# Re-mapping of the expert slot blocks onto partitions, with full-width row gathers and matching index, transpose and product layouts

A Trainium2 kernel in raw Bass, reviewed for correctness before it was run.

## The reference

~~~python
import math
import jax, jax.numpy as jnp
from jax import lax
import numpy as np
D_MODEL = 1024
BATCH = 1
SEQ = 512
DEPTH = 1
GRID_W = 64
HEAD_DIM = 64
ATTN_WIDTH = D_MODEL // 2
N_ATTN_HEADS = ATTN_WIDTH // HEAD_DIM
N_KV_HEADS = N_ATTN_HEADS // 4
KV_WIDTH = N_KV_HEADS * HEAD_DIM
SSM_WIDTH = D_MODEL // 2
SSM_HEAD_DIM = 64
SSM_HEADS = SSM_WIDTH // SSM_HEAD_DIM
SSM_GROUPS = 2
SSM_STATE = 128
SSM_CHUNK = 128
CONV_K = 5
XBC_WIDTH = SSM_WIDTH + 2 * SSM_GROUPS * SSM_STATE
D_MIX = ATTN_WIDTH + SSM_WIDTH
IN_SPLITS = (ATTN_WIDTH,
             ATTN_WIDTH + KV_WIDTH,
             ATTN_WIDTH + 2 * KV_WIDTH,
             ATTN_WIDTH + 2 * KV_WIDTH + SSM_WIDTH,
             ATTN_WIDTH + 2 * KV_WIDTH + SSM_WIDTH + XBC_WIDTH)
IN_WIDTH = IN_SPLITS[-1] + 2 * SSM_HEADS
Q_BLOCK = 128
ROPE_THETA = 10000.0
ROPE_AXIS_DIM = HEAD_DIM // 2
N_EXPERTS = 32
TOP_K = 4
D_EXPERT = D_MODEL
SWIGLU_LIMIT = 7.0
SWIGLU_ALPHA = 1.702
MOE_BLOCK = 128
EPS = 1e-6
kernel_name = "hymba_ssd_axial_gqa_moe_encoder"
def rms_norm(x, gain):
    xf = x.astype(jnp.float32)
    y = xf * lax.rsqrt(jnp.mean(xf * xf, axis=-1, keepdims=True) + EPS)
    return (y * gain.astype(jnp.float32)).astype(x.dtype)
def axial_rope_tables(seq_len):
    rows = seq_len // GRID_W
    row = jnp.repeat(jnp.arange(rows, dtype=jnp.float32), GRID_W)
    col = jnp.tile(jnp.arange(GRID_W, dtype=jnp.float32), rows)
    inv_freq = ROPE_THETA ** (-jnp.arange(0, ROPE_AXIS_DIM, 2, dtype=jnp.float32) / ROPE_AXIS_DIM)
    ang_r = row[:, None] * inv_freq
    ang_c = col[:, None] * inv_freq
    return jnp.cos(ang_r), jnp.sin(ang_r), jnp.cos(ang_c), jnp.sin(ang_c)
def rope_1d(x, cos, sin):
    x1, x2 = jnp.split(x, 2, axis=-1)
    c = cos[:, None, :].astype(x.dtype)
    s = sin[:, None, :].astype(x.dtype)
    return jnp.concatenate([x1 * c - x2 * s, x2 * c + x1 * s], axis=-1)
def axial_rope(x, tables):
    cr, sr, cc, sc = tables
    return jnp.concatenate([rope_1d(x[..., :ROPE_AXIS_DIM], cr, sr),
                            rope_1d(x[..., ROPE_AXIS_DIM:], cc, sc)], axis=-1)
def block_attention(q, k, v):
    b, l, h, d = q.shape
    g = h // N_KV_HEADS
    nb = l // Q_BLOCK
    scale = 1.0 / math.sqrt(d)
    qb = q.reshape(b, nb, Q_BLOCK, N_KV_HEADS, g, d).transpose(1, 0, 2, 3, 4, 5)
    def one_block(qi):
        s = jnp.einsum('bqkgd,bskd->bkgqs', qi, k).astype(jnp.float32) * scale
        p = jax.nn.softmax(s, axis=-1).astype(v.dtype)
        return jnp.einsum('bkgqs,bskd->bqkgd', p, v)
    o = lax.map(one_block, qb)
    return o.transpose(1, 0, 2, 3, 4, 5).reshape(b, l, h * d)
def ssd_chunked(x, dt, a, bm, cm):
    b, l, h, p = x.shape
    n = bm.shape[-1]
    c = l // SSM_CHUNK
    x = x.reshape(b, c, SSM_CHUNK, h, p)
    dt = dt.reshape(b, c, SSM_CHUNK, h)
    bm = bm.reshape(b, c, SSM_CHUNK, h, n)
    cm = cm.reshape(b, c, SSM_CHUNK, h, n)
    a_cum = jnp.cumsum(jnp.moveaxis(dt * a, 2, -1), axis=-1)
    xdt = x * dt[..., None]
    seg = a_cum[..., :, None] - a_cum[..., None, :]
    tri = jnp.tril(jnp.ones((SSM_CHUNK, SSM_CHUNK), dtype=bool))
    decay = jnp.exp(jnp.where(tri, seg, -jnp.inf))
    cb = jnp.einsum('bcqhn,bcshn->bchqs', cm, bm)
    y_diag = jnp.einsum('bchqs,bcshp->bcqhp', cb * decay, xdt)
    decay_to_end = jnp.exp(a_cum[..., -1:] - a_cum)
    states = jnp.einsum('bcshn,bchs,bcshp->bchpn', bm, decay_to_end, xdt)
    chunk_decay = jnp.exp(a_cum[..., -1])
    def step(carry, inp):
        st, dec = inp
        return carry * dec[..., None, None] + st, carry
    init = jnp.zeros((b, h, p, n), jnp.float32)
    _, prev = lax.scan(step, init, (jnp.moveaxis(states, 1, 0), jnp.moveaxis(chunk_decay, 1, 0)))
    prev = jnp.moveaxis(prev, 0, 1)
    y_off = jnp.einsum('bcqhn,bchpn,bchq->bcqhp', cm, prev, jnp.exp(a_cum))
    return (y_diag + y_off).reshape(b, l, h, p)
def ssm_branch(z, xbc, dt_raw, conv_w, conv_b, dt_bias, a_log, d_skip, norm_gain):
    b, l, _ = xbc.shape
    f32 = jnp.float32
    xbc = lax.conv_general_dilated(xbc, conv_w[:, None, :].astype(xbc.dtype), window_strides=(1,),
                                   padding=[(CONV_K // 2, CONV_K // 2)],
                                   dimension_numbers=('NWC', 'WIO', 'NWC'),
                                   feature_group_count=XBC_WIDTH) + conv_b
    xbc = jax.nn.silu(xbc)
    xs, bm, cm = jnp.split(xbc, [SSM_WIDTH, SSM_WIDTH + SSM_GROUPS * SSM_STATE], axis=-1)
    rep = SSM_HEADS // SSM_GROUPS
    xs = xs.reshape(b, l, SSM_HEADS, SSM_HEAD_DIM).astype(f32)
    bm = jnp.repeat(bm.reshape(b, l, SSM_GROUPS, SSM_STATE).astype(f32), rep, axis=2)
    cm = jnp.repeat(cm.reshape(b, l, SSM_GROUPS, SSM_STATE).astype(f32), rep, axis=2)
    dt = jax.nn.softplus(dt_raw.astype(f32).reshape(b, l, 2, SSM_HEADS) + dt_bias.astype(f32))
    a = -jnp.exp(a_log.astype(f32))
    y_fwd = ssd_chunked(xs, dt[:, :, 0], a[0], bm, cm)
    flip = lambda t: jnp.flip(t, axis=1)
    y_bwd = flip(ssd_chunked(flip(xs), flip(dt[:, :, 1]), a[1], flip(bm), flip(cm)))
    y = y_fwd + y_bwd + xs * d_skip.astype(f32)[:, None]
    y = y.reshape(b, l, SSM_WIDTH) * jax.nn.silu(z.astype(f32))
    y = rms_norm(y.reshape(b, l, SSM_GROUPS, SSM_WIDTH // SSM_GROUPS),
                 norm_gain.reshape(SSM_GROUPS, SSM_WIDTH // SSM_GROUPS))
    return y.reshape(b, l, SSM_WIDTH).astype(z.dtype)
def moe_ffn(h, w_router, b_router, w_gate, b_gate, w_up, b_up, w_down, b_down):
    b, l, d = h.shape
    t = h.reshape(-1, d)
    n_tok = t.shape[0]
    logits = (t @ w_router + b_router).astype(jnp.float32)
    top_val, top_idx = lax.top_k(logits, TOP_K)
    top_w = jax.nn.softmax(top_val, axis=-1)
    n_assign = n_tok * TOP_K
    flat_e = top_idx.reshape(-1)
    flat_tok = jnp.repeat(jnp.arange(n_tok, dtype=jnp.int32), TOP_K)
    flat_w = top_w.reshape(-1)
    counts = jnp.bincount(flat_e, length=N_EXPERTS)
    padded = (counts + MOE_BLOCK - 1) // MOE_BLOCK * MOE_BLOCK
    pad_end = jnp.cumsum(padded)
    pad_start = pad_end - padded
    start = jnp.cumsum(counts) - counts
    order = jnp.argsort(flat_e)
    sorted_e = flat_e[order]
    dest = pad_start[sorted_e] + jnp.arange(n_assign) - start[sorted_e]
    n_rows = n_assign + N_EXPERTS * MOE_BLOCK
    row_tok = jnp.zeros((n_rows,), jnp.int32).at[dest].set(flat_tok[order])
    row_w = jnp.zeros((n_rows,), jnp.float32).at[dest].set(flat_w[order])
    n_blocks = n_rows // MOE_BLOCK
    block_e = jnp.minimum(jnp.searchsorted(pad_end, jnp.arange(n_blocks) * MOE_BLOCK, side='right'),
                          N_EXPERTS - 1)
    xs = t[row_tok].reshape(n_blocks, MOE_BLOCK, d)
    def expert_block(args):
        xb, e = args
        g = xb @ w_gate[e] + b_gate[e]
        u = xb @ w_up[e] + b_up[e]
        g = jnp.minimum(g, SWIGLU_LIMIT)
        u = jnp.clip(u, -SWIGLU_LIMIT, SWIGLU_LIMIT)
        act = g * jax.nn.sigmoid(SWIGLU_ALPHA * g) * (u + 1.0)
        return act @ w_down[e] + b_down[e]
    ys = lax.map(expert_block, (xs, block_e)).reshape(n_rows, d)
    out = jnp.zeros_like(t).at[row_tok].add(ys * row_w[:, None].astype(t.dtype))
    return out.reshape(b, l, d)
def setup_inputs(seed: int = 0) -> dict:
    key = jax.random.key(seed)
    ks = jax.random.split(key, 24)
    f32 = jnp.float32
    nrm = lambda k, shape, s: jax.random.normal(k, shape, f32) * s
    gain = lambda k, shape: 1.0 + 0.02 * jax.random.normal(k, shape, f32)
    dt0 = jnp.exp(jax.random.uniform(ks[7], (DEPTH, 2, SSM_HEADS), f32) * (math.log(0.1) - math.log(0.001)) + math.log(0.001))
    return {
        "x": nrm(ks[0], (BATCH, SEQ, D_MODEL), 1.0),
        "norm_mix": gain(ks[1], (DEPTH, D_MODEL)),
        "w_in": nrm(ks[2], (DEPTH, D_MODEL, IN_WIDTH), D_MODEL ** -0.5),
        "q_norm": gain(ks[3], (DEPTH, HEAD_DIM)),
        "k_norm": gain(ks[4], (DEPTH, HEAD_DIM)),
        "conv_w": nrm(ks[5], (DEPTH, CONV_K, XBC_WIDTH), CONV_K ** -0.5),
        "conv_b": nrm(ks[6], (DEPTH, XBC_WIDTH), 0.02),
        "dt_bias": dt0 + jnp.log(-jnp.expm1(-dt0)),
        "a_log": jnp.log(jax.random.uniform(ks[8], (DEPTH, 2, SSM_HEADS), f32, 1.0, 16.0)),
        "d_skip": gain(ks[9], (DEPTH, SSM_HEADS)),
        "ssm_norm": gain(ks[10], (DEPTH, SSM_WIDTH)),
        "attn_norm": gain(ks[11], (DEPTH, ATTN_WIDTH)),
        "w_out": nrm(ks[12], (DEPTH, D_MIX, D_MODEL), D_MIX ** -0.5),
        "norm_ffn": gain(ks[13], (DEPTH, D_MODEL)),
        "w_router": nrm(ks[14], (DEPTH, D_MODEL, N_EXPERTS), D_MODEL ** -0.5),
        "b_router": nrm(ks[15], (DEPTH, N_EXPERTS), 0.01),
        "w_gate": nrm(ks[16], (DEPTH, N_EXPERTS, D_MODEL, D_EXPERT), D_MODEL ** -0.5),
        "b_gate": nrm(ks[17], (DEPTH, N_EXPERTS, D_EXPERT), 0.01),
        "w_up": nrm(ks[18], (DEPTH, N_EXPERTS, D_MODEL, D_EXPERT), D_MODEL ** -0.5),
        "b_up": nrm(ks[19], (DEPTH, N_EXPERTS, D_EXPERT), 0.01),
        "w_down": nrm(ks[20], (DEPTH, N_EXPERTS, D_EXPERT, D_MODEL), D_EXPERT ** -0.5),
        "b_down": nrm(ks[21], (DEPTH, N_EXPERTS, D_MODEL), 0.01),
    }
def reference(x, norm_mix, w_in, q_norm, k_norm, conv_w, conv_b, dt_bias, a_log, d_skip,
              ssm_norm, attn_norm, w_out, norm_ffn, w_router, b_router, w_gate, b_gate,
              w_up, b_up, w_down, b_down):
    b, l, _ = x.shape
    rope = axial_rope_tables(l)
    for i in range(DEPTH):
        hn = rms_norm(x, norm_mix[i])
        proj = hn @ w_in[i]
        q, k, v, z, xbc, dt_raw = jnp.split(proj, IN_SPLITS, axis=-1)
        q = axial_rope(rms_norm(q.reshape(b, l, N_ATTN_HEADS, HEAD_DIM), q_norm[i]), rope)
        k = axial_rope(rms_norm(k.reshape(b, l, N_KV_HEADS, HEAD_DIM), k_norm[i]), rope)
        v = v.reshape(b, l, N_KV_HEADS, HEAD_DIM)
        attn = rms_norm(block_attention(q, k, v), attn_norm[i])
        ssm = ssm_branch(z, xbc, dt_raw, conv_w[i], conv_b[i], dt_bias[i], a_log[i],
                         d_skip[i], ssm_norm[i])
        x = x + jnp.concatenate([attn, ssm], axis=-1) @ w_out[i]
        x = x + moe_ffn(rms_norm(x, norm_ffn[i]), w_router[i], b_router[i], w_gate[i], b_gate[i],
                        w_up[i], b_up[i], w_down[i], b_down[i])
    return x
_drawn_inputs = setup_inputs
def setup_inputs(seed=0):
    import zlib
    import numpy as np
    out = dict(_drawn_inputs(seed))
    spreads = {}
    factors = {'d_skip': 13.317, 'b_router': 2.782, 'b_gate': 8.0, 'b_up': 24.381, 'b_down': 8.0}
    for name, (base, spread) in spreads.items():
        noise = np.random.default_rng([zlib.crc32(name.encode()), seed]).standard_normal(out[name].shape)
        drawn = base * np.exp(spread * noise) if base else spread * noise
        out[name] = __import__('jax').numpy.asarray(drawn.astype(out[name].dtype))
    for name, factor in factors.items():
        out[name] = (out[name] * factor).astype(out[name].dtype)
    return out
~~~

## The kernel before

This version passed the check below.

Parts that the change does not touch are left out, as marked.

~~~python
import concourse.bass as bass
from concourse import mybir
from collections import namedtuple
from contextlib import ExitStack
import numpy as np
F32 = mybir.dt.float32
F32R = mybir.dt.float32r
I32 = mybir.dt.int32
U32 = mybir.dt.uint32
ALU = mybir.AluOpType
ACT = mybir.ActivationFunctionType
AX = mybir.AxisListType
P = 128
SEQ, DM = 512, 1024
NT = SEQ // P
KT = DM // P
HD = 64
NH, NKV = 8, 2
SH, SG, SN = 8, 2, 128
HPG = SH // SG
AW = NH * HD
KVW = NKV * HD
SW = SH * HD
GW = SW // SG
XBC = SW + 2 * SG * SN
CONV = 5
# ... lines 27 to 29 left out
INW = DT0 + 2 * SH
CT = XBC // P
NE, TOPK = 32, 4
DE = DM
EPS = 1e-6
LIMIT, ALPHA = 7.0, 1.702
GRID_W = 64
IW = 52
KP = 2
PIECES = KT // KP
NRING = 17
SLOT = 4096
NQ = 4
QW = DM // NQ
TOK = 32
MAX_GROUPS = 4
MAX_OVER = NE + SEQ * TOPK // P
GROUP = 16
FAR = 8192.0
RANK_GROUPS = [3, 3] + [5] * 2 + [4] * 3 + [3] * 7 + [2] * 15 + [1] * 3
FIXED = 2
PACE = 2.65
# ... lines 52 to 60 left out
RANK_AT = positions()
GROUPS_AT = [RANK_GROUPS[r] for r in RANK_AT]
# ... lines 63 to 71 left out
VISITS, AT = visits()
NV = len(VISITS)
OVER_TABLE = ("o", None, 0)
# ... lines 75 to 107 left out
TURNING = turning_uses()
UNITS = product_units()
STREAM = weight_stream()
SETS = 3
RING_AT = (0, 1, 12, 13, 16, 4, 5, 6, 2, 7, 8, 14, 15, 10, 11, 3, 9)
OVER_USES = [("d", 0), ("r", 0), ("x", 0), ("x", 1), ("a", 0), ("a", 1)]
C_LE, C_GE, C_GT, C_LT, C_ID, C_ONE, C_SLOT = (n * P for n in range(7))
C_REP = 7 * P
C_GM = C_REP + P
C_EPS = C_GM + MAX_GROUPS
C_ROW = C_EPS + 1
C_Q4 = C_ROW + 1
C_QB = C_Q4 + 1
C_RK = C_QB + 1
C_CAP = C_RK + 1
C_KCOL = C_CAP + 1
C_IOTA = C_KCOL + 1
C_TOK = C_IOTA + NE
C_FOLD = C_TOK + NT
C_COS = C_FOLD + 2 * SH
C_SIN = C_COS + NT * HD
C_END = C_SIN + NT * HD
def ranks_of_slots():
    out = np.zeros(P, int)
    for n in range(P):
        g, r = divmod(n, TOK)
        e, turn = r % 8, r // 8
        i = 4 * e + (2 * turn + turn // 2 + e // 4) % 4
        out[TOK * g + i] = n
    assert sorted(out) == list(range(P))
    return out
def constants():
    f = np.float32
    t, q = np.arange(P)[:, None], np.arange(P)[None, :]
    c = np.zeros((P, C_END), f)
    for at, m in ((C_LE, t <= q), (C_GE, t >= q), (C_GT, t > q), (C_LT, t < q), (C_ID, t == q)):
        c[:, at:at + P] = m
    c[:, C_ONE:C_ONE + P] = 1
    slot_rank = ranks_of_slots()
    c[:, C_SLOT:C_SLOT + P] = slot_rank
    c[:, C_IOTA:C_IOTA + NE] = q[:, 0:NE]
    half = HD // 2
    inv = (f(10000.0) ** (-np.arange(0, half, 2, dtype=f) / f(half))).astype(f)
    tok = np.arange(SEQ)
    ar = (tok // GRID_W).astype(f)[:, None] * inv
    ac = (tok % GRID_W).astype(f)[:, None] * inv
    cos = np.concatenate([np.cos(ar), np.cos(ar), np.cos(ac), np.cos(ac)], 1).astype(f)
    sin = np.concatenate([-np.sin(ar), np.sin(ar), -np.sin(ac), np.sin(ac)], 1).astype(f)
    c[:, C_COS:C_SIN] = cos.reshape(NT, P, HD).transpose(1, 0, 2).reshape(P, -1)
    c[:, C_SIN:C_END] = sin.reshape(NT, P, HD).transpose(1, 0, 2).reshape(P, -1)
    row = np.arange(P)
    c[:, C_REP:C_GM] = t % TOK == q % TOK
    c[:, C_GM:C_EPS] = t // TOK == np.arange(MAX_GROUPS)[None, :]
    c[:, C_EPS] = EPS
    c[:, C_ROW] = row
    c[:, C_Q4] = NQ * FAR + row // TOK
    c[:, C_QB] = row // TOK
    c[:, C_RK] = np.array(RANK_AT)[row % NE]
    c[:, C_CAP] = TOK * np.array(GROUPS_AT)[row % NE]
    first = np.maximum(FIXED - row, 0) * f(1 << 15) - row
    c[:, C_KCOL] = first
    c[:, C_TOK:C_FOLD] = np.arange(P)[:, None] + P * np.arange(NT) - FAR
    c[:, C_FOLD:C_COS] = t % 32 == 16 + q[:, 0:2 * SH]
    return c
def units():
    u = ["par"] + [f"xT{t}{h}" for t in range(NT) for h in "ab"]
    u += [f"xb{ch}" for ch in CHANNELS[:4]] + ["dt"]
    for n, ch in enumerate(CHANNELS[4:]):
# ... lines 176 to 205 left out
CHANNELS = (6, 7, 4, 5, 0, 1, 2, 3)
NPAIR = NT * NH // 2
PT, PV = 2, 3
YO, TS, OS = 2, 6, 8
RS, OP, TH, LG = 5, 8, 9, 10
STEPS = LG + 4 * (NT - 1) + 2
# ... lines 212 to 214 left out
def hybrid_layer(nc, d, out, hn):
    ctx = ExitStack()
    with ctx:
        def sem(name):
            return ctx.enter_context(nc.semaphore(name))
        big = ctx.enter_context(nc.sbuf_tensor("ring", [P, 8 * SLOT], F32))
        ring, rows = big[:, 0:6 * SLOT], big[:, 6 * SLOT:8 * SLOT]
        REST = 20440
        rest = ctx.enter_context(nc.sbuf_tensor("rest", [P, REST], F32))
        at = [0]
        def take(n):
            at[0] += n
            assert at[0] <= REST, at[0]
            return rest[:, at[0] - n:at[0]]
        def cut(ap, *sizes):
            names = "abcd"[:len(sizes)]
            return ap.rearrange(f"p ({' '.join(names)}) -> p {' '.join(names)}", **dict(zip(names, sizes)))
        const = take(C_END)
        c_le, c_ge, c_gt, c_lt, ident, ones, slot_rank = (const[:, n * P:(n + 1) * P] for n in range(7))
        cos_t = cut(const[:, C_COS:C_SIN], NT, HD)
        sin_t = cut(const[:, C_SIN:C_END], NT, HD)
        eps_c, row_c, tok_c = const[:, C_EPS:C_EPS + 1], const[:, C_ROW:C_ROW + 1], const[:, C_TOK:C_FOLD]
        one_c = ones[:, 0:1]
        fold_c = const[:, C_FOLD:C_COS]
        rep_c, gm_c = const[:, C_REP:C_GM], const[:, C_GM:C_EPS]
        iota = const[:, C_IOTA:C_IOTA + NE]
        q4_c, qb_c, rk_c, cap_c, kcol_c = (const[:, n:n + 1] for n in (C_Q4, C_QB, C_RK, C_CAP, C_KCOL))
        gains = take((NH + NKV) * HD)
        bias_w = rest[:, C_COS:C_END + (NH + NKV) * HD]
        dtb, alog, dsk = take(2 * SH), take(2 * SH), take(SH)
        brow = take(NE)
        NPAR = 8 + 8 + CONV * CT + 4 + 4 + 8
        pcol = take(NPAR)
        pc_mix, pc_cb, pc_cw = pcol[:, 0:8], pcol[:, 8:16], pcol[:, 16:16 + CONV * CT]
        pc_att, pc_ssm, pc_ffn = pcol[:, 56:60], pcol[:, 60:64], pcol[:, 64:72]
# ... lines 250 to 278 left out
        QKW = (NH + NKV) * HD
# ... lines 280 to 291 left out
        dtr, dta, dtv, da = (cut(dt_w[:, n * NT * 16:(n + 1) * NT * 16], NT, 16) for n in range(4))
        ex = cut(take(NT * 48), NT, 48)
        qss = take(10); qrs = take(10)
        nb = [take(2) for _ in range(2)]
        sums = cut(take(2 * NH), 2, NH)
        rsum = take(NH)
        nss = cut(take(3 * 8), 3, 8); nrs = cut(take(3 * 8), 3, 8)
        lg = cut(take(NT * NE), NT, NE)
        m8 = cut(take(NT * 8), NT, 8); ix8 = cut(take(NT * 8), NT, 8); ixf = cut(take(NT * 8), NT, 8)
        nmx = qss[:, 0:NT]; ws = cut(take(NT * TOPK), NT, TOPK); wsum = take(NT); wrec = take(NT)
        items_f = cut(take(2 * IW), 2, IW)
        expert_i, over_i = take(NE), take(IW)
        over_n = take(1)
        idx_g = [take(1) for _ in range(2)]
        pay = [cut(take(NT * 2), NT, 2) for _ in range(2)]
        dmask = [cut(take(MAX_GROUPS * 2), MAX_GROUPS, 2) for _ in range(2)]
        sidx = [take(MAX_GROUPS) for _ in range(8)]
        wv = [take(MAX_GROUPS) for _ in range(8)]
        bias_i = take(1)
        hT_b = [xc_w[:, n * DM:(n + 1) * DM] for n in range(2)]
        hrow = [xc_w[:, (2 + n) * DM:(3 + n) * DM] for n in range(2)]
        sg_b, sg_x = zs_w[:, 0:DM], dt_w
        yrow_b, gb = [qT_w[:, 0:DM], zs_w[:, DM:2 * DM]], kT_w
        aT_b = [br_w, qT_w[:, DM:2 * DM]]
        ub_b = [qk_w[:, n * DM:(n + 1) * DM] for n in range(2)]
        bias_x, hT_x = xpad_w[:, 0:3 * QW], xpad_w[:, 3 * QW:4 * QW]
        btab, onehot_x = bias_w[:, 0:3 * QW], bias_w[:, 3 * QW:3 * QW + NT * TOK]
        onehot = const[:, 0:NT * P]
        slots = [big[:, n * KP * DE:(n + 1) * KP * DE] for n in range(16)] + [xs_w]
        pieces = [cut(slots[n], KP, DE) for n in RING_AT]
        rt = qT_w.rearrange("p (a b) -> p a b", b=P)
        chosen, weighed = (rt[:, n:n + TOPK, :].rearrange("p k (t e) -> p t k e", t=NT) for n in (0, 11))
        msk = cut(rt[:, 4, :], NT, NE)
        cnt, nch, cume, cums = (rt[:, 7, n * NE:(n + 1) * NE] for n in range(4))
# ... lines 326 to 346 left out
        pair = [ctx.enter_context(nc.psum_tensor(f"pair{n}", [P, 1024], F32)) for n in range(4)]
        bank = [pair[n // 2][:, n % 2 * 512:n % 2 * 512 + 512] for n in range(8)]
        RINGB = 7
# ... lines 350 to 358 left out
        def freed(ins, u):
            ins.then_inc(psum_free[where[u][1]], 1)
        def wait_taken(eng, u):
            turn, b = where[u]
# ... lines 363 to 409 left out
        def bc(row, n=P):
            return row.partition_broadcast(n)
        def over(ap, k):
            return ap.unsqueeze(2).to_broadcast([P, ap.shape[1], k])
        def times(ap, k):
            return ap.unsqueeze(1).to_broadcast([P, k, ap.shape[1]])
        WEIGHTS = ("w_gate", "w_up", "w_down")
        def piece_source(m, e, r):
            return d[WEIGHTS[m]][0, e].rearrange("(r p k) n -> r p k n", p=P, k=KP)[r]
        BIASES = ("b_gate", "b_up", "b_down")
# ... lines 420 to 425 left out
        def visit(v):
            j, g, off = VISITS[v]
            turns = {(k, h): at_turn[k, v, h] for k, vv, h in TURNING if vv == v}
            return Visit(v, v % 2, j, g, off, v % 8, turns, {m: at_unit[m, v] for m in range(3)}, v // 2, scattered[v])
        visit_at = [[visit(v) for v in vs_] for vs_ in AT]
        every_visit = [vi for vs_ in visit_at for vi in vs_]
        def over_visit(q):
# ... lines 433 to 435 left out
                turns[u] = (3 * q + turn, bank_)
            for m in range(3):
                turn, set_ = divmod(len(UNITS) + m, SETS)
                units_[m] = (q + turn, set_)
            return Visit(q + NV, 0, None, MAX_GROUPS, None, 0, turns, units_, q + (NV + 1) // 2,
                         MAX_GROUPS * q + scattered[NV])
        def over_piece(q, i):
            turn, n = divmod(len(STREAM) + i, NRING)
            return q + turn, n
        def at_least(eng, sem_, n):
            if not (isinstance(n, int) and n <= 0):
                eng.wait_ge(sem_, n)
        def turn_bank(b):
            return bank[7 - b]
        def wait_turned(eng, use):
            turn, b = use
            eng.wait_ge(s_tfull[b], turn + 1)
            return turn_bank(b)
        def wait_turn_taken(eng, use):
            turn, b = use
            eng.wait_ge(s_tfree[b], turn + 1)
        def wait_unit(eng, unit):
            turn, n = unit
# ... lines 459 to 471 left out
        def before(vi, back):
            return every_visit[vi.n - back] if isinstance(vi.n, int) and vi.n >= back else None
        def turned_rows(vi):
            return hT_b[0] if vi.j is None else hT_x if vi.off else hT_b[vi.j % 2]
        def sg_rows(vi):
# ... lines 477 to 505 left out
        def _(sp):
            def load(n, e):
# ... lines 508 to 511 left out
                sp.dma_start(pieces[slot], piece_source(m, e, r)).then_inc(s_raw[slot], 16)
            sp.dma_start(const, d["const"]).then_inc(s_const, 16)
            for t in range(NT):
                sp.dma_start(xsb[:, t, :], x_d[t]).then_inc(s_x[t], 16)
            for n, (a, b) in enumerate(((XBC0, INW), (0, Z0), (Z0, XBC0))):
# ... lines 517 to 523 left out
                if n == 0:
                    for dst, src in ((dtb, d["dt_bias"][0].rearrange("a h -> (a h)")),
                                     (alog, d["a_log"][0].rearrange("a h -> (a h)")),
                                     (dsk, d["d_skip"][0]), (brow, d["b_router"][0]),
                                     (qk[:, 0:HD], d["q_norm"][0]), (qk[:, HD:2 * HD], d["k_norm"][0])):
                        sp.dma_start(dst, bc(src)).then_inc(s_rows, 16)
            wait_full(sp, f"z{NT - 1}")
            sp.dma_start(w_out_s, w_out_d[:, KT // 2:KT, :]).then_inc(s_wos, 16)
# ... lines 532 to 581 left out
            def over_loads(q):
                sp.wait_ge(s_done, q + 1)
                e = over_expert(sp, q)
                for m in range(3):
                    src = d[BIASES[m]][0, e]
                    for k in range(NQ):
                        sp.dma_start(bias_x[k * TOK:(k + 1) * TOK, m * QW:(m + 1) * QW],
                                     bc(src[k * QW:(k + 1) * QW], TOK)).then_inc(s_bover, 16)
                for m in range(3):
                    for r in range(PIECES):
# ... lines 592 to 596 left out
        def _(pool):
            wait_taken(pool, "par")
            pool.wait_ge(s_woa, 16)
            wait_full(pool, "kv0")
            for n in range(KT // 2):
                nc.gpsimd.tensor_tensor(out=w_out_a[:, n, :], in0=w_out_a[:, n, :],
                                        in1=pc_att[:, n:n + 1].to_broadcast([P, DM]), op=ALU.mult).then_inc(s_wog, 1)
            k = 0
            pool.wait_ge(s_da, 1)
            pool.wait_ge(s_const, 16)
            for c in range(NT):
                for di, mask in enumerate((c_gt, c_lt)):
                    for g in range(SG):
                        if k >= 2:
                            n = k - 2
                            wait_full(pool, f"sg{n // 4}{'fb'[n // 2 % 2]}{n % 2}")
                        elif k == 0:
                            wait_full(pool, f"xT{NT - 1}b")
                        nc.gpsimd.tensor_tensor(
                            out=sm[k % 2], in0=times(mask, HPG),
                            in1=over(da[:, c, di * SH + g * HPG:di * SH + (g + 1) * HPG], P),
                            op=ALU.mult).then_inc(s_sm, 1)
                        k += 1
            for c in range(NT):
                pool.wait_ge(s_zsig, c + 1)
                nc.gpsimd.tensor_tensor(out=zs[:, c, :], in0=zs[:, c, :], in1=xc[:, c, :], op=ALU.mult).then_inc(s_zg, 1)
            pool.wait_ge(s_wr, 16)
            nc.gpsimd.tensor_tensor(out=wr, in0=wr, in1=over(pc_ffn, NE), op=ALU.mult).then_inc(s_wrg, 1)
            wait_full(pool, f"yf{NT - 1}")
            wait_full(pool, f"os{NT - 1}b")
            nc.gpsimd.memset(xc_w[:, 2 * DM:4 * DM], 0.0).then_inc(s_zero, 1)
            pool.wait_ge(s_zero, 1)
            pool.wait_ge(s_of, NPAIR)
            p = nc.gpsimd
            p.tensor_copy(payload[:, :, :, 0], over(tok_c, NE)).then_inc(s_pay, 1)
            pool.wait_ge(s_hst, 16 * NT)
            def gather(vi):
                pool.wait_ge(s_idx, vi.n + 1)
                if back := before(vi, 2):
                    wait_turned(pool, back.turns["x", 1])
                if not isinstance(vi.n, int):
                    pool.sem_inc(s_moves, 1)
                c = vi.G * TOK
                p.indirect_dma_start(
                    out=hrow[vi.b][0:c, :], out_offset=None, in_=hn_d,
                    in_offset=bass.IndirectOffsetOnAxis(ap=idx_g[vi.b][0:c, :].bitcast(I32), axis=0),
                    bounds_check=SEQ - 1, oob_is_err=False).then_inc(s_gath[vi.b], 16)
            def scatter(vi):
                pool.wait_ge(s_y, vi.n + 1)
                at_least(pool, s_scat, vi.scattered * 16)
                if not isinstance(vi.n, int):
                    pool.sem_inc(s_moves, 1)
                for g in range(vi.G):
                    p.indirect_dma_start(
                        out=out_rows, out_offset=bass.IndirectOffsetOnAxis(ap=sidx[vi.ring][:, g:g + 1].bitcast(I32), axis=0),
                        in_=yrow_b[vi.b][:, g * QW:(g + 1) * QW], in_offset=None, bounds_check=SEQ * NQ - 1, oob_is_err=False,
                        compute_op=ALU.add).then_inc(s_scat, 16)
            for vi in visit_at[0]:
                gather(vi)
            pool.wait_ge(s_bi, 1)
            for m in range(3):
                p.indirect_dma_start(
                    out=btab[:, m * QW:(m + 1) * QW], out_offset=None, in_=bias_rows(m),
                    in_offset=bass.IndirectOffsetOnAxis(ap=bias_i.bitcast(I32), axis=0),
                    bounds_check=NE * NQ - 1, oob_is_err=False).then_inc(s_btab, 16)
            for vi in visit_at[1]:
                gather(vi)
            pool.wait_ge(s_ost, 16 * NT)
            for j in range(NE + 1):
                if j + 2 < NE:
                    for vi in visit_at[j + 2]:
                        gather(vi)
                if j:
                    for vi in visit_at[j - 1]:
                        scatter(vi)
            pool.wait_ge(s_over, 1)
            def over_rows(q):
                vi = over_visit(q)
                pool.wait_ge(s_scat, vi.scattered * 16)
                pool.sem_inc(s_done, 1)
                gather(vi)
                scatter(vi)
                pool.wait_ge(s_scat, (vi.scattered + MAX_GROUPS) * 16)
            overflow(pool, over_rows)
        @block.scalar
        def _(act):
# ... lines 683 to 690 left out
            for name, r0, n in (("norm_mix", 0, 8), ("conv_b", 8, 8), ("conv_w", 16, 40),
# ... lines 692 to 695 left out
                else:
                    src = src.rearrange("(c p) -> c p", p=P)
                act.dma_start(praw[r0:r0 + n, :], src).then_inc(s_par, 16)
            LN_AND_EXP = "natural_log_exp_and_others"
            nc.scalar.preload_act_table_set(LN_AND_EXP)
# ... lines 701 to 727 left out
            def take_qkv(t):
# ... lines 729 to 737 left out
                act.wait_ge(s_qss, t + 2)
                rms(qrs, qss, HD).then_inc(s_qrs, 1)
            def take_heads(t):
                copy_out(f"tq{t}", qT[:, :, t * P:(t + 1) * P])
                copy_out(f"tk{t}", kT[:, :, t * P:(t + 1) * P], NKV * P)
            seg = [0]
            def decays(c):
                if c == NT:
                    return
                for di in "fb":
                    for g in range(SG):
# ... lines 749 to 751 left out
                        elif k == 0:
                            wait_full(act, f"xT{NT - 1}b")
                        copy_exp = f"sg{c}{di}{g}"
                        ps = wait_full(act, copy_exp)
# ... lines 756 to 786 left out
            def weights(t):
                act.wait_ge(s_rt, t + 1)
                nc.scalar.activation(ws[:, t, :], m8[:, t, 0:TOPK], ACT.Exp, bias=nmx[:, t:t + 1],
                                     accum_out=wsum[:, t:t + 1]).then_inc(s_rte, 1)
            nc.scalar.preload_act_table_set(LN_AND_EXP)
            def store_normed(t):
                act.wait_ge(s_h, t + 1)
                act.dma_start(hn_d[t * P:(t + 1) * P, :], hrw).then_inc(s_hst, 16)
            for s in range(STEPS):
# ... lines 796 to 830 left out
                if (t := turn_at(s, TH, 4)) is not None:
                    if t:
                        wait_full(act, f"lg{t - 1}")
                        act.wait_ge(s_hst, 16 * t)
                    else:
                        wait_full(act, f"sb{NT - 1}")
                    copy_out(f"th{t}a", hrT[:, 0:4, :])
# ... lines 838 to 843 left out
                        weights(t)
            weights(NT - 1)
            def take_rows(vi):
                c = vi.G * TOK
                if back := before_turned(vi):
                    wait_unit(act, back.units[1])
                for h in range(2):
                    use = vi.turns["x", h]
                    ps = wait_turned(act, use)
                    nc.scalar.activation(turned_rows(vi)[:, 4 * h * c:4 * (h + 1) * c], ps[:, 0:4 * c],
                                         ACT.Copy).then_inc(s_tfree[use[1]], 1)
            def sigmoid(vi):
                act.wait_ge(s_sgin, vi.n + 1)
                if back := before_same_kind(vi):
                    act.wait_ge(s_act_, back.n + 1)
                w = vi.G * QW
                nc.scalar.activation(sg_rows(vi)[:, 0:w], gb[:, 0:w], ACT.Sigmoid, scale=ALPHA).then_inc(s_sg, 1)
            def take_act(vi):
                if back := before(vi, 2):
                    wait_unit(act, back.units[2])
                for h in range(last_part(vi) + 1):
# ... lines 865 to 867 left out
                    nc.scalar.activation(aT_b[vi.b][:, 2 * h * QW:2 * h * QW + w], ps[:, 0:w],
                                         ACT.Copy).then_inc(s_tfree[use[1]], 1)
            def weigh(vi):
                wait_unit_taken(act, vi.units[2])
                for g in range(vi.G):
                    y = yrow_b[vi.b][:, g * QW:(g + 1) * QW]
                    ins = nc.scalar.activation(y, y, ACT.Copy, scale=wv[vi.ring][:, g:g + 1])
                ins.then_inc(s_y, 1)
            for vi in visit_at[0]:
# ... lines 877 to 899 left out
        def _(dve):
# ... lines 901 to 910 left out
            for t in range(NT + 1):
                if t < NT:
                    dve.wait_ge(s_rstd, t + 1)
                    if t >= 2:
                        wait_full(dve, f"xT{t - 2}b")
                    v.tensor_scalar(out=xn[:, t % 2, :], in0=xsb[:, t, :], scalar1=rstd[:, t:t + 1], scalar2=None,
                                    op0=ALU.mult).then_inc(s_xn, 1)
# ... lines 918 to 963 left out
            def rotate(t):
                dve.wait_ge(s_qsq, t + 1)
                v.tensor_reduce(out=qss, in_=cut(qk2, 10, HD), axis=AX.X, op=ALU.add).then_inc(s_qss, 1)
                dve.wait_ge(s_qrs, t + 1)
                link(tt(cut(qk, 10, HD), cut(qk, 10, HD), over(qrs, HD)))
# ... lines 969 to 981 left out
                tt(qk3[:, 0:AW], qk3[:, 0:AW], qk2[:, 0:AW], ALU.add).then_inc(s_rot, 1)
            def by_head(ap):
                return cut(ap, SH, HD)
            seg = [0]
            def chunk(c):
# ... lines 987 to 994 left out
                elif c >= 2:
                    wait_full(dve, f"{'sf' if c == 2 else 'sb'}{c - 2}")
                else:
                    wait_taken(dve, f"cs{NT - 1}")
# ... lines 999 to 1056 left out
            def take_states(i):
                for n, (name, col, has) in enumerate((("yf", 0, i > 0), ("yb", 8, i < NT - 1))):
                    if has:
                        ps = wait_full(dve, f"{name}{i}")
                        freed(tt(by_head(ytmp[n]), by_head(ps[:, :]), over(ex[:, i, col:col + 8], HD)), f"{name}{i}")
            def choose(t):
                link(v.tensor_copy(ixf[:, t, :], ix8[:, t, :].bitcast(U32)))
                link(tt(chosen[:, t, :, :], times(iota, TOPK), over(ixf[:, t, 0:TOPK], NE), ALU.is_equal))
                v.tensor_reduce(out=msk[:, t, :], in_=chosen[:, t, :, :].rearrange("p k e -> p e k"), axis=AX.X,
                                op=ALU.add).then_inc(s_cnt, 1)
            def weigh(t):
                dve.wait_ge(s_rte, t + 1)
                link(v.reciprocal(wrec[:, t:t + 1], wsum[:, t:t + 1]))
                link(v.tensor_scalar(out=ws[:, t, :], in0=ws[:, t, :], scalar1=wrec[:, t:t + 1], scalar2=None,
                                     op0=ALU.mult))
                link(tt(weighed[:, t, :, :], chosen[:, t, :, :], over(ws[:, t, :], NE)))
                link(v.tensor_reduce(out=payload[:, t, :, 1], in_=weighed[:, t, :, :].rearrange("p k e -> p e k"),
                                     axis=AX.X, op=ALU.add))
            def place(out, before_, mask):
                return v.scalar_tensor_tensor(out=out, in0=cut(before_, out.shape[1], NE), scalar=1.0, in1=mask,
                                              op0=ALU.add, op1=ALU.mult)
            def onehot_tiles(vi, e, tiles):
                c = vi.G * TOK
                buf = cut((onehot_x if vi.off else onehot)[:, 0:NT * c], NT, c)
                for t in tiles:
                    v.tensor_scalar(out=buf[:, t, :], in0=slot_rank[:, 0:c], scalar1=vi.off + 1.0,
                                    scalar2=posm[:, t, bass.ds(e, 1)], op0=ALU.add, op1=ALU.is_equal)
            def add_rows(u, t, scaled):
                for h in range(2):
                    ps = wait_full(dve, f"{u}{t}{'ab'[h]}")
                    part = x1[:, t, h * 512:h * 512 + 512]
                    if scaled:
                        wait_taken(dve, f"os{t}{'ab'[h]}")
                        ins = v.scalar_tensor_tensor(out=part, in0=ps[:, :], scalar=nrs[:, 0, t:t + 1], in1=part,
                                                     op0=ALU.mult, op1=ALU.add)
                    else:
                        ins = tt(part, ps[:, :], part, ALU.add)
                    freed(ins, f"{u}{t}{'ab'[h]}")
# ... lines 1095 to 1179 left out
            freed(place(posm[:, NT - 1:NT, :], ps[:, 0:NE], msk[:, NT - 1:NT, :]), "cum")
            wait_taken(dve, "cum")
            def onehots(vi, e, tiles=range(NT)):
                if vi.n:
                    if back := next((w for w in every_visit[vi.n - 1::-1] if (w.off > 0) == (vi.off > 0)), None):
                        wait_turned(dve, back.turns["d", 0])
                onehot_tiles(vi, e, tiles)
                v.tensor_copy(pay[vi.b], payload[:, :, bass.ds(e, 1), :].rearrange("p a b c -> p a (b c)")).then_inc(s_oh, 1)
            def index(vi):
                c = vi.G * TOK
                use = vi.turns["d", 0]
                ps = wait_turned(dve, use)
                at_least(dve, s_gath[vi.b], vi.gathers * 16)
                v.tensor_scalar(out=idx_g[vi.b][0:c, :].bitcast(I32), in0=ps[0:c, 0:1], scalar1=FAR, scalar2=None,
                                op0=ALU.add).then_inc(s_idx, 1)
                v.tensor_tensor(out=dmask[vi.b][0:c, 0:vi.G, :],
                                in0=ps[0:c, 0:2].unsqueeze(1).to_broadcast([c, vi.G, 2]),
                                in1=gm_c[0:c, 0:vi.G].unsqueeze(2).to_broadcast([c, vi.G, 2]),
                                op=ALU.mult).then_inc(s_tfree[use[1]], 1)
            def places(vi):
                use = vi.turns["r", 0]
                ps = cut(wait_turned(dve, use)[:, 0:2 * vi.G], vi.G, 2)
                if isinstance(vi.n, int):
                    at_least(dve, s_scat, 16 * scattered[max(vi.n - 7, 0)])
                v.tensor_scalar(out=sidx[vi.ring][:, 0:vi.G].bitcast(I32), in0=ps[:, :, 0], scalar1=float(NQ),
                                scalar2=q4_c, op0=ALU.mult, op1=ALU.add)
                v.tensor_copy(wv[vi.ring][:, 0:vi.G], ps[:, :, 1]).then_inc(s_tfree[use[1]], 1)
            def by_group(ap, vi):
                return cut(ap[:, 0:vi.G * QW], vi.G, QW)
            def plus_bias(vi, dst, m):
                turn, n = vi.units[m]
# ... lines 1211 to 1267 left out
            ps = wait_full(dve, "prm")
            v.tensor_copy(expert_i.bitcast(I32), ps[:, 0:NE]).then_inc(s_tab, 1)
            freed(v.tensor_copy(cape, ps[:, NE:2 * NE]), "prm")
            wait_taken(dve, "prm")
# ... lines 1272 to 1298 left out
            def over_table():
                use = at_turn[OVER_TABLE]
                ps = wait_turned(dve, use)
                v.tensor_copy(items_f, cut(ps[:, 0:2 * IW], 2, IW)).then_inc(s_tfree[use[1]], 1)
                wait_turn_taken(dve, use)
                v.tensor_copy(over_i.bitcast(I32), items_f[:, 0, :]).then_inc(s_over, 1)
            dve.wait_ge(s_btab, 16 * 3)
            for j in range(NE + 1):
# ... lines 1307 to 1332 left out
            LINKS = 2
            within = [0]
            def over_steps(q):
# ... lines 1336 to 1344 left out
                for t in range(NT):
                    v.tensor_scalar(out=buf[:, t, :], in0=slot_rank, scalar1=items_f[:, 1, bass.ds(q, 1)],
                                    scalar2=posm[:, t, bass.ds(e, 1)], op0=ALU.add, op1=ALU.is_equal)
                v.tensor_copy(pay[0], payload[:, :, bass.ds(e, 1), :].rearrange("p a b c -> p a (b c)")).then_inc(s_oh, 1)
                index(vi)
                places(vi)
# ... lines 1351 to 1358 left out
        def _(pe):
            T = nc.tensor
# ... lines 1361 to 1365 left out
            def end(ins, u):
                ins.then_inc(psum_full[where[u][1]], 1)
            def transposes(u, ins_):
                ps = begin(u)
# ... lines 1370 to 1380 left out
            for t in range(NT):
                wait_taken(pe, f"xT{t}b")
            def conv_product(ps, ch, k):
                return T.matmul(ps[:, :], w_in[:, k, XBC0 + ch * P:XBC0 + (ch + 1) * P], hTm[:, k, :],
# ... lines 1385 to 1398 left out
            for n, ch in enumerate(CHANNELS[4:]):
# ... lines 1400 to 1403 left out
                if n == 0:
# ... lines 1405 to 1409 left out
                    end(last, "dtr")
            def project(u, t, a, b, src=None, w=None):
                src, w = (hTm, w_in) if src is None else (src, w)
                ps = begin(u)
# ... lines 1414 to 1488 left out
            def attend(p):
# ... lines 1490 to 1499 left out
                last.then_inc(s_of, 1)
            def out_half(u, src, w, h, between=None):
                ps = begin(u)
                for k in range(KT // 2):
# ... lines 1504 to 1580 left out
            def turning(use):
                turn, b = use
                at_least(pe, s_tfree[b], turn)
                return turn_bank(b)
            def turned(ins, use):
                ins.then_inc(s_tfull[use[1]], 1)
            def dispatch(vi):
                pe.wait_ge(s_oh, vi.n + 1)
                use = vi.turns["d", 0]
                ps = turning(use)
                c = vi.G * TOK
                buf = cut((onehot_x if vi.off else onehot)[:, 0:NT * c], NT, c)
                for t in range(NT):
                    last = T.matmul(ps[0:c, 0:2], buf[:, t, :], pay[vi.b][:, t, :], start=(t == 0), stop=(t == NT - 1))
                turned(last, use)
            def replicate(vi):
                wait_turn_taken(pe, vi.turns["d", 0])
                use = vi.turns["r", 0]
                ps = turning(use)
                c = vi.G * TOK
                turned(T.matmul(ps[:, 0:2 * vi.G], rep_c[0:c, :],
                                dmask[vi.b][0:c, 0:vi.G, :].rearrange("p a b -> p (a b)"), start=True, stop=True), use)
            def kp_rows(ap, blocks):
                return ap.rearrange("p (r i k) -> p r i k", r=blocks, k=KP)
            def turn_rows(vi):
                pe.wait_ge(s_gath[vi.b], 16 * (vi.gathers + 1))
                c = vi.G * TOK
                for h in range(2):
                    use = vi.turns["x", h]
                    ps = turning(use)
                    for k in range(4):
                        r, kk = divmod(4 * h + k, KP)
                        last = T.transpose(ps[:, k * c:(k + 1) * c], kp_rows(hrow[vi.b][0:c, :], PIECES)[:, r, :, kk],
                                           ident[0:c, 0:c])
                    turned(last, use)
            def turn_act(vi):
# ... lines 1617 to 1625 left out
            def product(vi, m, piece, first, last_visit, hooks=None):
                turn, n = vi.units[m]
                at_least(pe, s_ufree[n], turn)
                ps = pair[n]
                c = vi.G * TOK
                if m < 2:
                    for h in range(2):
                        wait_turn_taken(pe, vi.turns["x", h])
                    xT = cut(turned_rows(vi)[:, 0:KT * c], KT, c)
                else:
                    for h in range(last_part(vi) + 1):
                        wait_turn_taken(pe, vi.turns["a", h])
                    aT = aT_b[vi.b][:, 0:vi.G * QW].rearrange("p (g a q t) -> p g a q t", g=vi.G, a=2, q=NQ)
                for r in range(PIECES):
                    pturn, slot = piece(m, r)
                    if first:
                        pe.wait_ge(s_raw[slot], 16 * (pturn + 1))
                    for kk in range(KP):
                        k = r * KP + kk
                        if hooks and k in hooks:
                            hooks[k]()
                        for g in range(vi.G):
                            x = xT[:, k, g * TOK:(g + 1) * TOK] if m < 2 else aT[:, g, k % 2, k // 2, :]
                            for q in range(NQ):
                                last = T.matmul(ps[q * TOK:(q + 1) * TOK, g * QW:(g + 1) * QW], x,
                                                pieces[slot][:, kk, q * QW:(q + 1) * QW],
                                                start=(k == 0 and g % 2 == 0), stop=(k == KT - 1), skip_group_check=True)
                    if last_visit and r < PIECES - 1:
                        last.then_inc(s_used[slot], 1)
                last.then_inc(s_ufull[n], 1)
                return slot
            def stage(j, m, hooks=None):
                last_slot = None
                for n, vi in enumerate(visit_at[j]):
                    product(vi, m, lambda m, r: at_piece[m, j, r], n == 0, n == len(visit_at[j]) - 1,
                            hooks if n == 0 else None)
            def each(fn, vs_):
                for vi in vs_:
# ... lines 1664 to 1728 left out
INPUTS = ["x", "norm_mix", "w_in", "q_norm", "k_norm", "conv_w", "conv_b", "dt_bias", "a_log", "d_skip",
          "ssm_norm", "attn_norm", "w_out", "norm_ffn", "w_router", "b_router", "w_gate", "b_gate",
          "w_up", "b_up", "w_down", "b_down"]
def kernel(**inputs):
# ... lines 1733 to 1739 left out
    for name, a in arrays.items():
        d[name[3:]] = nc.dram_tensor(name, a.shape, mybir.dt.from_np(a.dtype), kind="ExternalInput").ap()
    out = nc.dram_tensor("out", (1, SEQ, DM), F32, kind="ExternalOutput").ap()
    hn = nc.dram_tensor("normed_rows", (SEQ, DM), F32, kind="Internal").ap()
# ... lines 1744 to 1747 left out
~~~

## The change

The slots of an expert visit are laid out so that groups 0, 1, 2 and 3 sit in partition blocks 0, 2, 1 and 3, so a visit of two or more groups gathers its rows across both halves of SBUF. Every main visit now issues its gather over all 128 partitions, and slots that do not belong to the visit get an index past the bounds check, so nothing is moved for them. The one-hot, dispatch and replicate widths follow the new layout. For a two-group visit the copy out of PSUM drops the unused middle block. Two index columns and four constant columns are partly paid for by placing `wsum` in spare columns of `qss`.

~~~diff
--- before.py
+++ after.py
@@ -121,20 +121,22 @@
 C_RK = C_QB + 1
 C_CAP = C_RK + 1
 C_KCOL = C_CAP + 1
 C_IOTA = C_KCOL + 1
-C_TOK = C_IOTA + NE
+C_FAR = C_IOTA + NE
+C_TOK = C_FAR + MAX_GROUPS
 C_FOLD = C_TOK + NT
 C_COS = C_FOLD + 2 * SH
 C_SIN = C_COS + NT * HD
 C_END = C_SIN + NT * HD
+BLOCK_AT = (0, 2, 1, 3)
 def ranks_of_slots():
     out = np.zeros(P, int)
     for n in range(P):
         g, r = divmod(n, TOK)
         e, turn = r % 8, r // 8
         i = 4 * e + (2 * turn + turn // 2 + e // 4) % 4
-        out[TOK * g + i] = n
+        out[TOK * BLOCK_AT[g] + i] = n
     assert sorted(out) == list(range(P))
     return out
 def constants():
     f = np.float32
@@ -156,9 +158,10 @@
     c[:, C_COS:C_SIN] = cos.reshape(NT, P, HD).transpose(1, 0, 2).reshape(P, -1)
     c[:, C_SIN:C_END] = sin.reshape(NT, P, HD).transpose(1, 0, 2).reshape(P, -1)
     row = np.arange(P)
     c[:, C_REP:C_GM] = t % TOK == q % TOK
-    c[:, C_GM:C_EPS] = t // TOK == np.arange(MAX_GROUPS)[None, :]
+    c[:, C_GM:C_EPS] = t // TOK == np.array(BLOCK_AT)[None, :]
+    c[:, C_FAR:C_TOK] = np.where(slot_rank[:, None] < TOK * np.arange(1, MAX_GROUPS + 1)[None, :], FAR, 3 * FAR)
     c[:, C_EPS] = EPS
     c[:, C_ROW] = row
     c[:, C_Q4] = NQ * FAR + row // TOK
     c[:, C_QB] = row // TOK
@@ -236,9 +239,9 @@
         eps_c, row_c, tok_c = const[:, C_EPS:C_EPS + 1], const[:, C_ROW:C_ROW + 1], const[:, C_TOK:C_FOLD]
         one_c = ones[:, 0:1]
         fold_c = const[:, C_FOLD:C_COS]
         rep_c, gm_c = const[:, C_REP:C_GM], const[:, C_GM:C_EPS]
-        iota = const[:, C_IOTA:C_IOTA + NE]
+        iota, far_c = const[:, C_IOTA:C_IOTA + NE], const[:, C_FAR:C_TOK]
         q4_c, qb_c, rk_c, cap_c, kcol_c = (const[:, n:n + 1] for n in (C_Q4, C_QB, C_RK, C_CAP, C_KCOL))
         gains = take((NH + NKV) * HD)
         bias_w = rest[:, C_COS:C_END + (NH + NKV) * HD]
         dtb, alog, dsk = take(2 * SH), take(2 * SH), take(SH)
@@ -297,13 +300,13 @@
         rsum = take(NH)
         nss = cut(take(3 * 8), 3, 8); nrs = cut(take(3 * 8), 3, 8)
         lg = cut(take(NT * NE), NT, NE)
         m8 = cut(take(NT * 8), NT, 8); ix8 = cut(take(NT * 8), NT, 8); ixf = cut(take(NT * 8), NT, 8)
-        nmx = qss[:, 0:NT]; ws = cut(take(NT * TOPK), NT, TOPK); wsum = take(NT); wrec = take(NT)
+        nmx = qss[:, 0:NT]; ws = cut(take(NT * TOPK), NT, TOPK); wsum = qss[:, NT:2 * NT]; wrec = take(NT)
         items_f = cut(take(2 * IW), 2, IW)
         expert_i, over_i = take(NE), take(IW)
         over_n = take(1)
-        idx_g = [take(1) for _ in range(2)]
+        idx_g, idx_w = [take(1) for _ in range(2)], [take(1) for _ in range(2)]
         pay = [cut(take(NT * 2), NT, 2) for _ in range(2)]
         dmask = [cut(take(MAX_GROUPS * 2), MAX_GROUPS, 2) for _ in range(2)]
         sidx = [take(MAX_GROUPS) for _ in range(8)]
         wv = [take(MAX_GROUPS) for _ in range(8)]
@@ -441,8 +444,14 @@
                          MAX_GROUPS * q + scattered[NV])
         def over_piece(q, i):
             turn, n = divmod(len(STREAM) + i, NRING)
             return q + turn, n
+        def spread(vi):
+            return TOK if vi.off else 3 * TOK if vi.G < MAX_GROUPS else P
+        def index_of(vi):
+            return idx_w[vi.b] if vi.G == MAX_GROUPS else idx_g[vi.b]
+        def turned_width(vi):
+            return TOK * (vi.G + (vi.G == 2))
         def at_least(eng, sem_, n):
             if not (isinstance(n, int) and n <= 0):
                 eng.wait_ge(sem_, n)
         def turn_bank(b):
@@ -623,10 +632,12 @@
             pool.wait_ge(s_wr, 16)
             nc.gpsimd.tensor_tensor(out=wr, in0=wr, in1=over(pc_ffn, NE), op=ALU.mult).then_inc(s_wrg, 1)
             wait_full(pool, f"yf{NT - 1}")
             wait_full(pool, f"os{NT - 1}b")
+            for n in range(2):
+                nc.gpsimd.memset(idx_g[n][3 * TOK:P, :], 1.0).then_inc(s_zero, 1)
             nc.gpsimd.memset(xc_w[:, 2 * DM:4 * DM], 0.0).then_inc(s_zero, 1)
-            pool.wait_ge(s_zero, 1)
+            pool.wait_ge(s_zero, 3)
             pool.wait_ge(s_of, NPAIR)
             p = nc.gpsimd
             p.tensor_copy(payload[:, :, :, 0], over(tok_c, NE)).then_inc(s_pay, 1)
             pool.wait_ge(s_hst, 16 * NT)
@@ -635,12 +646,12 @@
                 if back := before(vi, 2):
                     wait_turned(pool, back.turns["x", 1])
                 if not isinstance(vi.n, int):
                     pool.sem_inc(s_moves, 1)
-                c = vi.G * TOK
+                c = TOK if vi.off else P
                 p.indirect_dma_start(
                     out=hrow[vi.b][0:c, :], out_offset=None, in_=hn_d,
-                    in_offset=bass.IndirectOffsetOnAxis(ap=idx_g[vi.b][0:c, :].bitcast(I32), axis=0),
+                    in_offset=bass.IndirectOffsetOnAxis(ap=index_of(vi)[0:c, :].bitcast(I32), axis=0),
                     bounds_check=SEQ - 1, oob_is_err=False).then_inc(s_gath[vi.b], 16)
             def scatter(vi):
                 pool.wait_ge(s_y, vi.n + 1)
                 at_least(pool, s_scat, vi.scattered * 16)
@@ -849,10 +860,14 @@
                     wait_unit(act, back.units[1])
                 for h in range(2):
                     use = vi.turns["x", h]
                     ps = wait_turned(act, use)
-                    nc.scalar.activation(turned_rows(vi)[:, 4 * h * c:4 * (h + 1) * c], ps[:, 0:4 * c],
-                                         ACT.Copy).then_inc(s_tfree[use[1]], 1)
+                    rows_, w = turned_rows(vi)[:, 4 * h * c:4 * (h + 1) * c], turned_width(vi)
+                    if w > c:
+                        rows_, src = cut(rows_, 4, 2, TOK), cut(ps[:, 0:4 * w], 4, 3, TOK)[:, :, 0:3:2, :]
+                    else:
+                        src = ps[:, 0:4 * c]
+                    nc.scalar.activation(rows_, src, ACT.Copy).then_inc(s_tfree[use[1]], 1)
             def sigmoid(vi):
                 act.wait_ge(s_sgin, vi.n + 1)
                 if back := before_same_kind(vi):
                     act.wait_ge(s_act_, back.n + 1)
@@ -1075,9 +1090,9 @@
             def place(out, before_, mask):
                 return v.scalar_tensor_tensor(out=out, in0=cut(before_, out.shape[1], NE), scalar=1.0, in1=mask,
                                               op0=ALU.add, op1=ALU.mult)
             def onehot_tiles(vi, e, tiles):
-                c = vi.G * TOK
+                c = spread(vi)
                 buf = cut((onehot_x if vi.off else onehot)[:, 0:NT * c], NT, c)
                 for t in tiles:
                     v.tensor_scalar(out=buf[:, t, :], in0=slot_rank[:, 0:c], scalar1=vi.off + 1.0,
                                     scalar2=posm[:, t, bass.ds(e, 1)], op0=ALU.add, op1=ALU.is_equal)
@@ -1185,13 +1200,13 @@
                         wait_turned(dve, back.turns["d", 0])
                 onehot_tiles(vi, e, tiles)
                 v.tensor_copy(pay[vi.b], payload[:, :, bass.ds(e, 1), :].rearrange("p a b c -> p a (b c)")).then_inc(s_oh, 1)
             def index(vi):
-                c = vi.G * TOK
+                c = spread(vi)
                 use = vi.turns["d", 0]
                 ps = wait_turned(dve, use)
                 at_least(dve, s_gath[vi.b], vi.gathers * 16)
-                v.tensor_scalar(out=idx_g[vi.b][0:c, :].bitcast(I32), in0=ps[0:c, 0:1], scalar1=FAR, scalar2=None,
+                v.tensor_scalar(out=index_of(vi)[0:c, :].bitcast(I32), in0=ps[0:c, 0:1], scalar1=far_c[0:c, vi.G - 1:vi.G], scalar2=None,
                                 op0=ALU.add).then_inc(s_idx, 1)
                 v.tensor_tensor(out=dmask[vi.b][0:c, 0:vi.G, :],
                                 in0=ps[0:c, 0:2].unsqueeze(1).to_broadcast([c, vi.G, 2]),
                                 in1=gm_c[0:c, 0:vi.G].unsqueeze(2).to_broadcast([c, vi.G, 2]),
@@ -1587,25 +1602,25 @@
             def dispatch(vi):
                 pe.wait_ge(s_oh, vi.n + 1)
                 use = vi.turns["d", 0]
                 ps = turning(use)
-                c = vi.G * TOK
+                c = spread(vi)
                 buf = cut((onehot_x if vi.off else onehot)[:, 0:NT * c], NT, c)
                 for t in range(NT):
                     last = T.matmul(ps[0:c, 0:2], buf[:, t, :], pay[vi.b][:, t, :], start=(t == 0), stop=(t == NT - 1))
                 turned(last, use)
             def replicate(vi):
                 wait_turn_taken(pe, vi.turns["d", 0])
                 use = vi.turns["r", 0]
                 ps = turning(use)
-                c = vi.G * TOK
+                c = spread(vi)
                 turned(T.matmul(ps[:, 0:2 * vi.G], rep_c[0:c, :],
                                 dmask[vi.b][0:c, 0:vi.G, :].rearrange("p a b -> p (a b)"), start=True, stop=True), use)
             def kp_rows(ap, blocks):
                 return ap.rearrange("p (r i k) -> p r i k", r=blocks, k=KP)
             def turn_rows(vi):
                 pe.wait_ge(s_gath[vi.b], 16 * (vi.gathers + 1))
-                c = vi.G * TOK
+                c = turned_width(vi)
                 for h in range(2):
                     use = vi.turns["x", h]
                     ps = turning(use)
                     for k in range(4):
@@ -1644,9 +1659,10 @@
                         k = r * KP + kk
                         if hooks and k in hooks:
                             hooks[k]()
                         for g in range(vi.G):
-                            x = xT[:, k, g * TOK:(g + 1) * TOK] if m < 2 else aT[:, g, k % 2, k // 2, :]
+                            col = TOK * (BLOCK_AT[g] if vi.G > 2 else g)
+                            x = xT[:, k, col:col + TOK] if m < 2 else aT[:, g, k % 2, k // 2, :]
                             for q in range(NQ):
                                 last = T.matmul(ps[q * TOK:(q + 1) * TOK, g * QW:(g + 1) * QW], x,
                                                 pieces[slot][:, kk, q * QW:(q + 1) * QW],
                                                 start=(k == 0 and g % 2 == 0), stop=(k == KT - 1), skip_group_check=True)
~~~

## The check

The check is the build for the chip, then a run in the instruction-level simulator with its race detector on. The run must end, and the outputs must be finite and agree with the reference within bounds. The ways it can end:

A. it passes
B. a data race: two accesses to the same memory (SBUF, PSUM or DRAM) that nothing orders, a PSUM bank conflict among them
C. a semaphore race: a wait that different increments can meet, or an increment or clear that is not ordered with a wait and can change what the wait sees
D. deadlock or hang: instructions wait on each other for ever, whether the build finds the cycle, the simulator stops, or the run times out
E. NaN or inf turns up in an output or on the way
F. wrong values: finite, but they differ from the reference by more than the check allows
G. a read of memory that was never written or still holds another tile's data, or an access out of bounds
H. the build refuses the kernel: no space, an operand or instruction that the hardware rules do not allow, or a check of the builder such as low-precision accumulation
I. the chip stops the program with an error

## The review, before the run

**Slot mapping.** `out[TOK * BLOCK_AT[g] + i] = n` puts ranks 0–31 in block 0, 64–95 in block 1, 32–63 in block 2 and 96–127 in block 3. `gm_c` uses `t // TOK == BLOCK_AT[g]`, so column g selects the block that holds group g. `replicate` sums rows with equal `p % TOK`, so its output column g is still group g. `spread` gives 96 for G of 1 to 3, which covers blocks 0, 2 and 1. It gives 128 for G = 4 and for overflow visits (`off` is None). It gives 32 for `off` visits, which have one group because `hT_x` is QW = 8·32 wide.

**Extra one-hot slots.** A G = 1 visit now also matches ranks 32–95.
- The index adds `far_c[:, G-1]`, which is FAR when `slot_rank < 32·G` and 3·FAR otherwise.
- A foreign token gives tok + 16384, a foreign empty slot 24576, and an own empty slot 8192. All exceed `SEQ - 1`.
- `dmask` multiplies foreign blocks by 0, so `sidx` and `wv` see only the visit's own tokens. Overflow still starts at the same cap.

**Index buffers.**
- Main visits with G < 4 read `idx_g[0:128]`. DVE writes rows 0–95, and the pool memset writes rows 96–127.
- The memset value 1.0 read as int32 is 1065353216, which is out of bounds and skipped.
- `idx_w` is written whole for every G = 4 or overflow visit, so no unwritten index is read.
- An `off` visit writes and reads rows 0–31 only. Separating `idx_w` keeps rows 96–127 of `idx_g` untouched.
- Reuse is held by `at_least(dve, s_gath[vi.b], vi.gathers * 16)`, which counts both index buffers because the semaphore follows `vi.b`.

**s_zero.** Three pool increments meet `wait_ge(s_zero, 3)`. The DVE rows and the memset rows of `idx_g` are disjoint partitions.

**hrow.** The gather names 128 rows, but `wait_turned(pool, back.turns["x", 1])` already waits for every PE read of that buffer two visits back. Skipped rows hold zeros from the full memset or older finite rows, so reading block 1 for G = 2 is defined.

**Transpose and copy.**
- `turned_width` is 32, 96, 96, 128. Four transposes at 96 use 384 of 512 columns.
- For G = 2, `cut(ps[:, 0:4 * w], 4, 3, TOK)[:, :, 0:3:2, :]` has shape 4×2×32, equal to the destination, and keeps blocks 0 and 2.
- `product` then uses column 32·g for G ≤ 2 and 32·BLOCK_AT[g] above. For G = 3 that is 0, 64, 32 in a 96-wide row. All agree.

**Onehot region.** It overlays the masks at `const[:, 0:512]`. A small visit now writes 384 columns. `RANK_GROUPS` starts with 3, 3 and `FIXED = 2` suggests those come first, so an earlier visit would already have written that width. `positions()` is not shown. Reuse waits on the previous visit's dispatch.

**wsum in qss.** Columns 4–7 do not meet `nmx` in 0–3. The last q/k statistics are read by ACT in `rms`. The chain `s_qrs`, DVE, `s_rt`, ACT orders that read before the first `accum_out`. The column had no visible initialisation before, so nothing shown depends on a preset value.

**Constants.** `far_c` lies before C_COS, so `bias_w` does not overwrite it, and it is outside `onehot`.

**Numerics.** Integers up to 24576 are exact in fp32. The groups' arithmetic is unchanged.

**Operand rules.** The memset starts at partition 96 with 32 partitions, and `far_c` is one fp32 [c, 1] scalar. Dispatch at M = 96 and replicate at K = 96 were already used for G = 3.

**Least trust.** The `rest` budget deserves the least trust. The net growth is 4 + 2 − 4 = 2 words against `assert at[0] <= REST`, and the total cannot be summed from the visible lines. The moved `wsum` suggests the slack was counted. The second doubt is a hidden late use of `qss`.

Chances: A 0.87, B 0.03, C 0.01, D 0.01, E 0.01, F 0.03, G 0.01, H 0.03, I 0.00.

Forecast: A

## The result

The version failed with a data race.

~~~text
RaceCondition: Serialization hazard (Pool instruction with Q7 core 0 writing SBUF partitions 96-111 then Pool instruction with Q7 core 6 writing SBUF partitions 96-111): the earlier instruction is Pool instruction #32 and engine Pool is only synchronized with Pool instructions through #30 when the current instruction issues; two Q7 cores both reading, or both writing, the same 16 SBUF partitions at the same time can corrupt data and hang the Pool engine (seen on trn2 hardware). Make the Pool engine wait for the earlier instruction's completion before it issues the current one.
Earlier instruction:
I-1776 :  PL Memset out=[dt.float32@rest_set+1981621:[[20440, 32], [1, 1]]] mode=Const constant=1065353216  update:S[rows_zeroed]++1
Current instruction:
I-1777 :  PL Memset out=[dt.float32@rest_set+4435:[[20440, 128], [1, 2048]]] mode=Const constant=0  update:S[rows_zeroed]++1
~~~

## The repair

A later version passed the same check. Against the failing version:

~~~diff
--- before.py
+++ after.py
@@ -629,18 +629,19 @@
             for c in range(NT):
                 pool.wait_ge(s_zsig, c + 1)
                 nc.gpsimd.tensor_tensor(out=zs[:, c, :], in0=zs[:, c, :], in1=xc[:, c, :], op=ALU.mult).then_inc(s_zg, 1)
             pool.wait_ge(s_wr, 16)
             nc.gpsimd.tensor_tensor(out=wr, in0=wr, in1=over(pc_ffn, NE), op=ALU.mult).then_inc(s_wrg, 1)
             wait_full(pool, f"yf{NT - 1}")
             wait_full(pool, f"os{NT - 1}b")
             for n in range(2):
                 nc.gpsimd.memset(idx_g[n][3 * TOK:P, :], 1.0).then_inc(s_zero, 1)
+                pool.wait_ge(s_zero, n + 1)
             nc.gpsimd.memset(xc_w[:, 2 * DM:4 * DM], 0.0).then_inc(s_zero, 1)
             pool.wait_ge(s_zero, 3)
             pool.wait_ge(s_of, NPAIR)
             p = nc.gpsimd
             p.tensor_copy(payload[:, :, :, 0], over(tok_c, NE)).then_inc(s_pay, 1)
             pool.wait_ge(s_hst, 16 * NT)
             def gather(vi):
                 pool.wait_ge(s_idx, vi.n + 1)
                 if back := before(vi, 2):
~~~

## Why

The fault lies in three Pool memsets issued back to back. The change puts `nc.gpsimd.memset(idx_g[n][3 * TOK:P, :], 1.0).then_inc(s_zero, 1)` in a loop over two buffers. The older `nc.gpsimd.memset(xc_w[:, 2 * DM:4 * DM], 0.0).then_inc(s_zero, 1)` follows directly. The only wait on them, `pool.wait_ge(s_zero, 3)`, comes after the third.

The two instructions in the message share no bytes.
- The earlier one starts at element 1981621. With a row of 20440 elements that is 96 · 20440 + 19381: partition 96, column 19381, one column, 32 partitions. Its constant 1065353216 is the bit pattern of 1.0, so it is one of the index memsets. Its name stands directly before the current instruction's, so in code order it is the one for `n = 1`.
- The current one covers columns 4435 to 6482 on all 128 partitions and is the zeroing of `xc_w`.

What they share is partitions. The message puts Q7 core 0 on partitions 96–111 for the 32-partition memset and Q7 core 6 on the same partitions for the 128-partition one. The natural reading is that cores are counted from an instruction's own start partition. The message gives only these two points, so the rule is inferred.

The Trainium skill, "GPSIMD Engine Reference", states that a Pool core starts its share of the next instruction without waiting for the other cores. Core 6 may therefore begin the wide memset while core 0 is still writing the narrow one. The message says the same in counts: the earlier instruction is #32 and Pool is synchronised only through #30.

The version before had no such pair. Every compute instruction printed in its Pool block spans 128 partitions, so each core keeps the same 16 partitions throughout them. The new memsets are the first narrow ones. The wide instructions ahead of them were not objected to, which fits the synchronisation through #30. The two narrow memsets start at the same partition and have the same width, so the same core serves the same rows in both.

The repair adds one line, `pool.wait_ge(s_zero, n + 1)`, inside the loop. After the second trip Pool waits until `s_zero` is 2. Both narrow memsets have then completed on all cores before the wide one is issued. The semaphore is raised at completion, so this is real ordering and a cure of the reported hazard, not a way to quiet the check.

The wait in the first trip, for 1, is probably not needed, because a single `wait_ge(s_zero, 2)` before the wide memset would cover both (not run). The later `wait_ge(s_zero, 3)` is unchanged. It protects what follows, and it could never protect the third memset from the first two.

The rest of the change stays as it was in the version that passed: `BLOCK_AT`, `far_c`, `idx_w`, the widths, the strided PSUM copy and the placement of `wsum`. None of it had to change for the check to pass.

The evidence does not settle whether the pair with `n = 0` would also have been reported, since the run names one pair. It also does not show whether the two writes overlap in time on a chip.

## On a chip

By the tool's message, yes: two Q7 cores writing the same 16 partitions at the same time can corrupt data and hang the Pool engine, which it says was seen on trn2 hardware. The skill page cited above supports the missing order between the cores, but it speaks of stale reads and not of two writers. No run on a chip is shown for this kernel, and the narrow memset writes only one word per partition, so how often it would strike is open.

## The review in hindsight

The step that went wrong is "**s_zero.** Three pool increments meet `wait_ge(s_zero, 3)`. The DVE rows and the memset rows of `idx_g` are disjoint partitions." The count is right, but the review compared Pool only with DVE. It says nothing of the three memsets against one another.

Under operand rules it even wrote "The memset starts at partition 96 with 32 partitions", and used that only for legality.

The code shows the suspicious pattern before any run. Two memsets on `[3 * TOK:P, :]` stand directly before one on all 128 partitions, with the only wait behind all three, while every other compute instruction printed in the Pool block is 128 partitions wide.

The Trainium skill, "GPSIMD Engine Reference", says consecutive Pool instructions are no barrier between cores, which should have raised the chance of B above 0.03. It also says core k owns partitions 16k to 16k+15. Taken literally, that puts core 6 on rows 96–111 in both memsets, so the exact core assignment could not be read off beforehand.

## What to carry to other kernels

When a Pool instruction on a subset of partitions is added next to full-width ones, check every pair with no completion wait between them, adjacent or not, that touches the same 16-partition blocks, even where the bytes are disjoint. If the two instructions start at different partitions, different Q7 cores may serve the same rows, and program order does not hold them apart. Put a wait on the earlier instruction's completion semaphore between the two; a wait after the last of the group comes too late.
